# A change to a kernel

A Trainium2 kernel in Tile. Each change is traced through the code before it is run; then its result is given, and at the end why.

## The inputs

From the reference program:

~~~python
D_MODEL = 2048
BATCH = 1
SEQ = 512
DEPTH = 1
GRID_W = 64
CTX_LEN = 256
M_HEADS = 4
M_V = D_MODEL // 2
M_DV = M_V // M_HEADS
M_QK = M_V // 2
M_DQK = M_QK // M_HEADS
M_CHUNK = 64
R_W = D_MODEL // 2
R_N = 64
R_HEADS = R_W // R_N
R_LORA_W = 64
R_LORA_A = 64
R_LORA_G = 160
D_MIX = M_V + R_W
SPLIT_SIZES = (M_QK, M_QK, M_V, M_V, 4 * M_HEADS, R_W, R_W, R_W, 2 * R_LORA_W, 2 * R_LORA_A, R_LORA_G)
N_IN = 2 * M_QK + 2 * M_V + 4 * M_HEADS + 3 * R_W + 2 * R_LORA_W + 2 * R_LORA_A + R_LORA_G
D_FF = ((8 * D_MODEL // 3 + 255) // 256) * 256
NORM_EPS = 1e-6
GN_EPS = 64e-5
kernel_name = "hybrid_mlstm_rwkv7_prefix_dit_block"
_first_inputs = setup_inputs
_narrow_inputs = setup_inputs
~~~

The reference program's inputs, by name, type and shape:

~~~text
x: float32 [1, 512, 2048]
c: float32 [1, 2048]
ctx: float32 [1, 256, 2048]
c_ctx: float32 [2048]
w_mod: float32 [1, 2048, 12288]
b_mod: float32 [1, 12288]
g_norm1: float32 [1, 2048]
g_norm2: float32 [1, 2048]
w_in: float32 [1, 2048, 6576]
m_conv_w: float32 [1, 3, 1024]
m_conv_b: float32 [1, 1024]
m_gate_b: float32 [1, 4, 4]
m_norm_g: float32 [1, 1024]
r_w0: float32 [1, 2, 1024]
r_w_up: float32 [1, 2, 64, 1024]
r_a0: float32 [1, 2, 1024]
r_a_up: float32 [1, 2, 64, 1024]
r_g_up: float32 [1, 160, 1024]
r_k_k: float32 [1, 1024]
r_k_a: float32 [1, 1024]
r_r_k: float32 [1, 16, 64]
r_gn_w: float32 [1, 1024]
r_gn_b: float32 [1, 1024]
w_out: float32 [1, 2048, 2048]
f_w_up: float32 [1, 2048, 5632]
f_w_gate: float32 [1, 2048, 5632]
f_conv_w: float32 [1, 3, 3, 5632]
f_conv_b: float32 [1, 5632]
f_w_down: float32 [1, 5632, 2048]
g_final: float32 [2048]
~~~

## The kernel

This version passes the check below. Parts that the changes do not touch are left out, as marked.

~~~python
import math
import numpy as np
import concourse.bass as bass
import concourse.tile as tile
from concourse import mybir
F32 = mybir.dt.float32
F32R = mybir.dt.float32r
AF = mybir.ActivationFunctionType
ALU = mybir.AluOpType
PSUM = bass.MemoryType.PSUM
DRAM = bass.MemoryType.DRAM
P = 128
D = 2048
KT = D // P
NX = 512
NC_ = 256
# ... lines 17 to 20 left out
GF = 4
NG = FT // GF
MH = 4
DV = 256
NPAIR = 8
# ... lines 26 to 32 left out
T_MISC, T_LW, T_LA, T_R, T_KR, T_Q, T_K, T_O, T_LG = 0, 1, 2, 3, 11, 19, 23, 27, 35
# ... lines 34 to 42 left out
GCOL = {}
for _h in range(MH):
    GCOL[_h] = _h
    GCOL[32 + _h] = 4 + _h
    GCOL[64 + _h] = 8 + _h
# ... lines 48 to 54 stand in the diff
def body(tc, A, dbg=None):
    nc = tc.nc
    pe, dve, act, pool, sp = nc.tensor, nc.vector, nc.scalar, nc.gpsimd, nc.sync
    dbg = dbg or {}
    cnt = [0]
    def nm(s):
        cnt[0] += 1
        return f"{s}_{cnt[0]}"
    class Pool:
        def __init__(self, name, **kw):
            self.cm = tc.tile_pool(name=name, bufs=1, reuse_waits="tile", **kw)
            self.p = self.cm.__enter__()
        def __call__(self, tag, shape, bufs=1, dt=F32):
            return self.p.tile(list(shape), dt, tag=tag, name=nm(tag), bufs=bufs)
# ... lines 69 to 74 left out
    cst = Pool("cst")
    wp = Pool("wp")
    hp = Pool("hp")
    sm = Pool("sm")
    PB = {"acc": 2, "pre": 2, "ct": 1, "R": 3}
    def PS(tag, shape):
        return ps.tile(list(shape), F32, tag=tag, name=nm(tag), bufs=PB[tag])
    def DT(tag, shape, bufs=1):
        return dr.tile(list(shape), F32, tag=tag, name=nm(tag), bufs=bufs)
    def dump(name, ap):
        if name in dbg:
            sp.dma_start(dbg[name], ap)
    def cload(name, shape):
        t = cst("c_" + name, shape)
        sp.dma_start(t, A[name])
        return t
    rk = Pool("rk")
    rp = Pool("rp")
    cvec = rp("r_up", [P, KT, 2])
    sp.dma_start(cvec, A["cvec"])
    ones = cload("ones", [P, P])
    ctxv = [hp("H", [P, 8, NC_], 8) for _ in range(2)]
    for i in range(2):
        sp.dma_start(ctxv[i], A["ctxT"][:, 8 * i:8 * i + 8, :])
    selg = cload("selg", [P, 2])
    vecs = cload("vecs", [P, NV])
    ident = cload("ident", [P, P])
    bones = cload("bones", [P, P])
# ... lines 103 to 110 stand in the diff
        o = VO[name] + j
        return vecs[:, o:o + n]
    cpad = rp("r_kr", [P, KT, 32])
    pool.memset(cpad, 0.0)
    act.activation(cpad[:, :, 0:2], cvec, AF.Silu)
    csil = cst("csil", [P, KT])
    pool.tensor_copy(csil, cpad[:, :, 0])
    mod = cst("mod", [P, 96])
    modc = cst("modc", [P, 32])
    wm_tags = [("r_Gp", 2), ("r_KR", 1), ("r_BK", 1), ("t_X", 1), ("r_Gp", 2), ("t_Y", 1)]
    wm_i = [0]
    def ada_chunk(j):
        pt = PS("pre", [P, 512])
        def part(k, wm):
            c = k % 4
            pe.matmul(pt[32 * c:32 * c + 32, :], cpad[:, k, :], wm, start=k < 4, stop=k >= 12, tile_position=(0, 32 * c))
        for q in range(0, 8, 4):
            wm = hp("H", [P, 2, 2, 512], 8)
            sp.dma_start(wm, A["wmod"][j, q:q + 2].rearrange("q p g n -> p q g n"))
            for i in range(4):
                part(2 * q + i, wm[:, i // 2, i % 2, :])
            for i in range(2, 4):
                tg, nb = wm_tags[wm_i[0] % len(wm_tags)]
                wm_i[0] += 1
                wm = rp(tg, [P, 2, 512], nb)
                sp.dma_start(wm, A["wmod"][j, q + i])
                for g in range(2):
                    part(2 * (q + i) + g, wm[:, g, :])
        rs = sm("sq", [P, 512], 2)
        act.copy(rs, pt)
        pm = PS("R", [P, 4, 2])
        for i in range(4):
            pe.matmul(pm[:, i, :], rs[:, i * P:(i + 1) * P], selg, start=True, stop=True)
# ... lines 144 to 150 stand in the diff
        acc = sm("adacc", [P, 512], 2)
        for k in range(KT):
            wm = sm("am", [P, 512], 2)
            sp.dma_start(wm, A["wmod"][j, k // 2, :, k % 2, :])
            if k == 0:
                dve.tensor_scalar(acc, wm, csil[:, k:k + 1], None, ALU.mult)
            else:
                dve.scalar_tensor_tensor(acc, wm, csil[:, k:k + 1], acc, ALU.mult, ALU.add)
        late.append((j, acc))
    def ada_finish(j, acc):
        pm = PS("pre", [P, 4])
# ... lines 162 to 167 stand in the diff
        act.activation(dst, dst, AF.Exp, scale=-0.5)
        v = sm("sq", [P, 512], 2)
        dve.tensor_scalar(v[:, :n], src, scale, eps_ap, ALU.mult, ALU.add)
        dve.tensor_tensor(t[:, :n], dst, dst, ALU.mult)
        dve.scalar_tensor_tensor(t[:, :n], t[:, :n], -0.5, v[:, :n], ALU.mult, ALU.mult)
        dve.scalar_tensor_tensor(dst, t[:, :n], 1.5, dst, ALU.add, ALU.mult)
    def small_rsqrt(dst, src, scale, eps_ap, n, w):
        t = sm("srs" + w, [P, 8], 2)
        v = sm("srv" + w, [P, 8], 2)
        dve.tensor_scalar(v[:, :n], src, scale, eps_ap, ALU.mult, ALU.add)
        act.activation(t[:, :n], v[:, :n], AF.Ln)
        act.activation(dst, t[:, :n], AF.Exp, scale=-0.5)
# ... lines 180 to 191 stand in the diff
        act.activation(hi, t, AF.Identity, bias=sh)
        dve.scalar_tensor_tensor(lo, t, sh, hi.bitcast(F32), ALU.add, ALU.subtract)
    def split(t, hi, lo):
        act.copy(hi, t)
        dve.tensor_tensor(lo, t, hi.bitcast(F32), ALU.subtract)
    class HT:
        def __init__(self, n):
            self.n = n
            self.per = 4 * 512 // n
            self.hi, self.lo = [], []
            for _ in range(KT // self.per):
                for l in (self.hi, self.lo):
                    l.append(hp("H", [P, 4, 512], 8, F32R))
# ... lines 205 to 208 left out
        def h(self, k):
            return self._v(self.hi, k)
        def l(self, k):
            return self._v(self.lo, k)
    def modulated(src, rstd, gsc, sh, H, ks=range(KT)):
        for k in ks:
            t = sm("sq", [P, 512], 2)
            dve.scalar_tensor_tensor(t[:, :H.n], src(k), gsc[:, k:k + 1], rstd[:, :H.n], ALU.mult, ALU.mult)
            split_affine(t[:, :H.n], sh[:, k:k + 1], H.h(k), H.l(k))
    def wload(src, shape):
        with tc.high_priority(ahead_[0]):
            raw = wp("wraw", shape, 2)
# ... lines 221 to 227 stand in the diff
        if pt is None:
            pt = PS("acc", [P, 512])
        for half in range(2):
            hi, lo = wload(src[half], [P, 8, P])
            for k8 in range(8):
                k = half * 8 + k8
                pe.matmul(pt[:, :n], hi[:, k8, :], H.h(k), start=k == 0, stop=False)
                pe.matmul(pt[:, :n], hi[:, k8, :], H.l(k), start=False, stop=False)
                pe.matmul(pt[:, :n], lo[:, k8, :], H.h(k), start=False, stop=k == KT - 1)
        return pt
    def proj_cm(t, H):
        return proj(A["wcm"][t], H)
    def proj_tm(t, H, evac):
        ntt = H.n // P
        pts = [PS("acc", [P, 512]) for _ in range(ntt // 2)]
        for q in range(4):
            hi, lo = wload(A["wtm"][t, q], [P, 4, 256])
# ... lines 245 to 253 left out
        for tt in range(ntt):
# ... lines 255 to 269 left out
    rows_d = DT("rows_d", [2, MH, 4, NX])
    mlast = cst("mlast", [64, 2])
    tokb = cst("tokb", [P, 14, 8])
    em = cst("em", [P, 4, 8])
    RW = {0: slice(0, 4), 1: slice(32, 36)}
    def conv1d(pt, j, n, dst):
        act.activation(dst, pt[:, :n], AF.Identity, bias=V("cb", j), scale=V("cw", 8 + j))
        dve.scalar_tensor_tensor(dst[:, 1:n], pt[:, 0:n - 1], V("cw", j), dst[:, 1:n], ALU.mult, ALU.add)
        dve.scalar_tensor_tensor(dst[:, 0:n - 1], pt[:, 1:n], V("cw", 16 + j), dst[:, 0:n - 1], ALU.mult, ALU.add)
    def scan(out, d0, d1, init, op0, op1):
        dve.tensor_tensor_scan(out, d0, d1, init, op0, op1)
    def hslot(*sizes):
        t = hp("H", [P, 2048], 8)
        o = 0
        for z in sizes:
            yield t[:, o:o + z]
# ... lines 286 to 303 stand in the diff
            pe.transpose(pt[:, j, :], s, ident[0:64, 0:64])
        n = len(srcs)
# ... lines 306 to 357 stand in the diff
            act.copy(t[:, :n], pt[:, :n])
        else:
            act.activation(t[:, :n], pt[:, :n], fn)
        act.dma_start(dst, t[:, :n])
    def mlstm_v(h, H, dst):
        proj_tm(4 + h, H, lambda tt, s: keep(s, DV, dst[h, tt]))
    def mlstm_qk(i, H, dst):
# ... lines 365 to 379 stand in the diff
        pool.memset(va[:, :, DV:DV + 1], 1.0)
        sp.dma_start(nmask, A["nmask"])
        Em = {}
# ... lines 383 to 393 stand in the diff
                t0, t1 = (128 * j, NX) if d == 0 else (0, 128 * j + 128)
                ne = t1 - t0
                E = mid[:, 256 * d:256 * d + 256] if ne == 256 else big[:, pos[ne]:pos[ne] + ne]
                do = 128 * j - t0
                dg = E[:, do:do + 128]
                sp.dma_start(dg, rows_d[d, h, j:j + 1, 128 * j:128 * j + 128].to_broadcast([P, 128]))
                dve.scalar_tensor_tensor(dg, dg, tokb[:, 2 + j, dh:dh + 1], nmask[:, d, :], ALU.add, ALU.add)
                act.activation(dg, dg, AF.Exp)
                if t1 - t0 > 128:
                    jj, a0, a1 = (j + 1, 128 * j + 128, NX) if d == 0 else (j - 1, 0, 128 * j)
                    og = E[:, a0 - t0:a1 - t0]
                    sp.dma_start(og, rows_d[d, h, jj:jj + 1, a0:a1].to_broadcast([P, a1 - a0]))
                    act.activation(og, og, AF.Exp, bias=tokb[:, 6 + j, dh:dh + 1])
                Em[(d, 2 + j)] = (E, t0)
        sp.dma_start(qTx, qx_d[h])
        sp.dma_start(kTx[:, NC_:NC_ + NX], kx_d[h])
        sp.dma_start(va[:, :, 0:DV], vx_d[h].rearrange("a p v -> p a v"))
        if h == 0:
# ... lines 412 to 418 stand in the diff
                n = E.shape[-1]
                dve.scalar_tensor_tensor(E, pS[:, t0:t0 + n], QS, E, ALU.mult, ALU.mult)
        ssq = sm("m_ssq", [P, 4], 2)
        for tt in range(4):
# ... lines 423 to 429 stand in the diff
                    pe.matmul(pn, E[:, 128 * tt - t0:128 * tt - t0 + 128], (vc[:, j, :] if j < 2 else va[:, j - 2, :]), start=i == 0, stop=i == len(use) - 1)
                act.activation(dn[:, d:d + 1], pn[:, 256:257], AF.Abs)
# ... lines 432 to 453 stand in the diff
    lw = {}
    la = {}
    Mst = DT("Mst", [NPAIR, 2, P, 64])
    v_d = {"c": DT("v_c", [4, 2, P, 256]), "x": DT("v_x", [4, 4, P, 256])}
    class Unit:
        pass
    def vproj(p, H, seg):
        proj_tm(p, H, lambda tt, s: keep(s, 256, v_d[seg][p, tt]))
    def pair_shared(p, seg):
        n = NX if seg == "x" else NC_
        s = K()
        s.kr = rp("r_kr", [P, NX])
        s.kk = rp("r_kk", [P, NX])
        sp.dma_start(s.kr[:, :n], kr_d[seg][p])
        act.activation(s.kk[:, :n], s.kr[:, :n], AF.Copy, scale=V("rkk", p))
        sq = sm("sq", [P, 512], 2)
        act.activation(sq[:, :n], s.kk[:, :n], AF.Square)
        pn = PS("pre", [P, 512])
        pe.matmul(pn[:, :n], bones, sq[:, :n], start=True, stop=True)
        act.activation(sq[:, :n], pn[:, :n], AF.Ln, bias=BK12)
        act.activation(sq[:, :n], sq[:, :n], AF.Exp, scale=-0.5)
        dve.tensor_tensor(s.kk[:, :n], s.kk[:, :n], sq[:, :n], ALU.mult)
        if seg == "x":
            s.r = rp("r_r", [P, NX])
            sp.dma_start(s.r, r_d[p])
        s.up = rp("r_up", [P, 2, 2, P])
        sp.dma_start(s.up, A["rup"][p])
        return s
    def prep(p, s, seg, d=None):
# ... lines 483 to 495 left out
        for j, (pt, t, vn) in enumerate(((pw, sg, "w0"), (pa, a, "a0"))):
# ... lines 497 to 502 left out
        cum = rp("r_cum", [P, NX])
# ... lines 504 to 508 left out
        for d in dirs:
            rev = slice(None, None, -1) if d else slice(None)
# ... lines 511 to 520 left out
        act.activation(E2, cum, AF.Exp, scale=EH)
# ... lines 522 to 560 left out
        us = []
# ... lines 562 to 567 left out
    def tsolve(units):
        X = rp("t_X", [64, 32, 32], 1)
        Y = rp("t_Y", [64, 32, 32], 1)
        so = DT("ts_o", [2, 64, 32, 32], 4)
        off = [0, 32]
        def blocks(u, b):
            bs = slice(32 * b, 32 * b + 32)
            for g in range(u.nch // 4):
                q = u.p0 + b * u.q + 8 * g
                yield slice(q, q + 8), u.G_d[u.c0 // 4 + g, bs, :, :, bs].rearrange("s c h t -> (c h) s t")
        for u in units:
            u.q, u.p0, u.so = 2 * u.nch, off[u.d], so
            off[u.d] += 2 * u.q
            for b in range(2):
                for ps_, g in blocks(u, b):
                    sp.dma_start((X if u.d == 0 else Y)[ps_], g)
        assert off == [32, 64]
        dve.tensor_copy(X[32:64], Y[32:64].rearrange("p s t -> p t s"))
        T1 = rp("t_T", [64, 256], 1)
        x = X
        dve.memset(x.rearrange("p s t -> p (s t)")[:, 0:1024:33], 1.0)
        for t in range(30, 0, -1):
            m = 31 - t
            w = T1[:, 0:t * m].rearrange("p (s t) -> p s t", t=m)
            dve.tensor_tensor(w, x[:, 0:t, t:t + 1].to_broadcast([64, t, m]), x[:, t:t + 1, t + 1:32].to_broadcast([64, t, m]), ALU.mult)
            dve.tensor_tensor(x[:, 0:t, t + 1:32], x[:, 0:t, t + 1:32], w, ALU.add)
        act.copy(Y, x.rearrange("p s t -> p t s"))
        sp.dma_start(so[0], X)
        sp.dma_start(so[1], Y)
        for u in units:
            for b in range(2):
                for ps_, g in blocks(u, b):
                    sp.dma_start(g, (X if u.d == 0 else Y)[ps_])
    def chain_load(u, tt):
# ... lines 602 to 610 left out
        sp.dma_start(o.UV[64:128], v_d[u.seg][u.p // 2, tt, :, po:po + 128].rearrange("(b t) v -> t b v", b=2))
        fwd = u.d == 0
        fa, fb = (slice(0, 32), slice(32, 64)) if fwd else (slice(32, 64), slice(0, 32))
        XT = rk("t_XT", [64, 4, 32], 2)
        q = u.p0 + (0 if fwd else u.q) + 4 * tt
        sp.dma_start(XT[fa], u.so[1 if fwd else 0, q:q + 4].rearrange("a s t -> s a t"))
        pw = PS("ct", [64, 256])
# ... lines 618 to 620 left out
        ws = XT.rearrange("s a t -> s (a t)")
        act.copy(ws[fb], pw[fb, 0:128])
        for i in range(4):
            pe.matmul(px[fa, 32 * i:32 * i + 32], ws[fb, 32 * i:32 * i + 32], o.G[fb, i // 2, i % 2, fb], start=True, stop=True)
# ... lines 625 to 637 stand in the diff
        ci = c % 2
        UV = o.UV[:, ci, :]
        bank = PS("R", [P, 4, P])
        pR, pU, pM = (bank[:, i, :] for i in range(3))
        pU = pU[0:64]
        H2 = [slice(64 * h, 64 * h + 64) for h in range(2)]
        pe.matmul(pR[0:kc], o.KB[:, ci, 0:kc], u.M, start=True, stop=False, skip_group_check=True)
        for h, hs in enumerate(H2):
            pe.matmul(pR[0:64, hs], o.G[64:128, ci, h, 0:64], UV[64:128, hs], start=False, stop=True, skip_group_check=True)
        Rs = rk("r_Rs", [64, P], 2)
        act.copy(Rs, pR[0:64])
        for h, hs in enumerate(H2):
            pe.matmul(pU[:, hs], o.G[0:64, ci, h, 0:64], Rs[:, hs], start=False, stop=True, skip_group_check=True)
        act.copy(UV[0:64], pU)
        if not (x and last):
            pe.matmul(pM, o.KB[:, ci, kc:kc + 128], UV, start=not x, stop=True, skip_group_check=True)
# ... lines 654 to 671 stand in the diff
                ops.append((tt, chain_load(u, tt)))
# ... lines 673 to 679 stand in the diff
        dve.tensor_tensor(kd, kd, s.r, ALU.mult)
        rk2 = rk("r_rk2", [P, 2], 2)
        pool.tensor_scalar(rk2, bones2, V("rrk", p), None, ALU.mult)
        pb = PS("pre", [P, 4, 2])
        for tt in range(4):
            pe.matmul(pb[:, tt, :], kd[:, 128 * tt:128 * tt + 128], rk2, start=True, stop=True)
        bo = rk("r_bo", [P, 8], 6)
        act.copy(bo, pb.rearrange("p a b -> p (a b)"))
# ... lines 688 to 702 stand in the diff
        small_rsqrt(rs, mu, 1.0 / 64, BGN, 8, "r")
        dve.tensor_tensor(g4(y), g4(y), b8(rs), ALU.mult)
# ... lines 705 to 711 stand in the diff
        gs = sq.rearrange("p a b -> p (a b)")
        sp.dma_start(gs, g_d[p])
        pt = PS("ct", [P, 512])
        for tt in range(4):
            pe.transpose(pt[:, 128 * tt:128 * tt + 128], y[:, tt, :], ident)
        dve.scalar_tensor_tensor(gs, pt, V("gnb", p), gs, ALU.add, ALU.mult)
        sp.dma_start(yT[p], gs)
        dump(f"y{p}", gs)
    def half_cm(t, H, half, pt):
        hi, lo = wload(A["wcm"][t][half], [P, 8, P])
        for k8 in range(8):
            k = half * 8 + k8
            f = dict(stop=k8 == 7, skip_group_check=True)
            pe.matmul(pt, hi[:, k8, :], H.h(k), start=k8 == 0, **f)
            pe.matmul(pt, hi[:, k8, :], H.l(k), start=False, **f)
            pe.matmul(pt, lo[:, k8, :], H.h(k), start=False, **f)
    def half_tm(t, H, half, pt):
        for q in range(2 * half, 2 * half + 2):
            hi, lo = wload(A["wtm"][t, q], [P, 4, 256])
            for k4 in range(4):
                k = q * 4 + k4
                for tt in range(2):
                    o = pt[:, tt * 256:tt * 256 + 256]
                    xs = slice(tt * P, tt * P + P)
                    f = dict(stop=k % 8 == 7, skip_group_check=True)
                    pe.matmul(o, H.h(k)[:, xs], hi[:, k4, :], start=k % 8 == 0 and tt == 0, **f)
                    pe.matmul(o, H.l(k)[:, xs], hi[:, k4, :], start=False, **f)
                    pe.matmul(o, H.h(k)[:, xs], lo[:, k4, :], start=False, **f)
    ctx_plan = [("r_G", 6, ("cm", T_LW, T_LA))]
# ... lines 741 to 751 stand in the diff
                act.copy(d, pt)
            else:
                for i, t in enumerate(ts):
                    pt = PS("acc", [P, 512])
                    half_cm(t, H, 0, pt[:, 0:NC_])
                    act.copy(d[:, i * NC_:i * NC_ + NC_], pt[:, 0:NC_])
            part.append(d)
        return part
    def ctx_finish(H, part):
        for d, (_, _, (kind, *ts)) in zip(part, ctx_plan):
            if kind == "tm":
                pt = PS("acc", [P, 512])
                half_tm(ts[0], H, 1, pt)
                t = ev()
# ... lines 766 to 771 stand in the diff
                half_cm(T, H, 1, pt)
                t = ev()
                dve.tensor_tensor(t[:, 0:NC_], pt, d[:, i * NC_:i * NC_ + NC_], ALU.add)
                if T in (T_LW, T_LA):
                    q, tag, f = (lw, "w", AF.Tanh) if T == T_LW else (la, "a", AF.Copy)
                    q["c"] = rk("r_l" + tag, [P, NX], 1)[:, 0:NC_]
                    act.activation(q["c"], t[:, 0:NC_], f)
                elif T >= T_K:
                    conv1d(t[:, 0:NC_], 4 + T - T_K, NC_, t[:, NC_:2 * NC_])
# ... lines 781 to 787 stand in the diff
        ks = slice(8 * half, 8 * half + 8)
        for j in range(2 * half, 2 * half + 2):
            ada_chunk(j)
            ada_chunk(4 + j)
        for i, t in enumerate((mod, modc)):
            dve.scalar_tensor_tensor(gsc[:, ks, i], t[:, 16 + 8 * half:24 + 8 * half], 1.0, V("g1", 8 * half, 8), ALU.add, ALU.mult)
        if half == 0:
            Hc = HT(NC_)
# ... lines 796 to 810 stand in the diff
        pm = proj_cm(T_MISC, Hx)
        lg = [sm("am", [P, NX], 2) for _ in range(2)]
        act.activation(lg[1], pm, AF.Sigmoid)
        keep(pm, NX, mi_d["x"])
        act.activation(lg[0], proj_cm(T_LG, Hx), AF.Sigmoid)
        for p in range(NPAIR):
            gu = ev()[:, 0:2 * P].rearrange("p (a b) -> p a b", b=P)
            sp.dma_start(gu, A["rgup"][p])
            pg = PS("acc", [P, 512])
# ... lines 820 to 826 left out
        keep(proj_cm(T_R + p, Hx), NX, r_d[p])
    def x_head(h):
        mlstm_qk(h, Hx, qx_d)
        mlstm_qk(4 + h, Hx, kx_d)
# ... lines 831 to 871 stand in the diff
            x_pair(p + 1)
        if p == 0:
            for i, (t, q) in enumerate((("w", lw), ("a", la))):
                q["x"] = rk("r_l" + t, [P, NX], 1)
# ... lines 876 to 889 stand in the diff
    Hm = HT(NX)
    def mix(k):
        t = ev()
        sp.dma_start(t, hmT[k] if k < 8 else yT[k - 8])
        split(t, Hm.h(k), Hm.l(k))
    def out_half(m, half):
        pt = PS("acc", [P, 512])
        hi, lo = wload(A["wout"][m][half], [P, 8, P])
        for k8 in range(8):
            k = half * 8 + k8
            pe.matmul(pt, hi[:, k8, :], Hm.h(k), start=k8 == 0, stop=False)
            pe.matmul(pt, hi[:, k8, :], Hm.l(k), start=False, stop=False)
            pe.matmul(pt, lo[:, k8, :], Hm.h(k), start=False, stop=k8 == 7)
        return pt
    for k in range(8):
        mix(k)
    for m in range(KT):
        t = xload(m)
# ... lines 908 to 914 stand in the diff
    rk.close()
    gsc2 = cst("gsc2", [P, KT])
    dve.scalar_tensor_tensor(gsc2, mod[:, 64:80], 1.0, V("g2", 0, 16), ALU.add, ALU.mult)
    fp = Pool("fp")
    x1 = fp("x1", [P, KT, NX])
    for m in range(KT):
        sp.dma_start(x1[:, m, :], x1_d[m])
# ... lines 922 to 928 stand in the diff
    sp.dma_start(fvec, A["fvec"])
    up = [fp(f"upad{i}", [P, GH + 2, GW + 2]) for i in range(2)]
    for t in up:
        pool.memset(t, 0.0)
    def ff_tile(f):
        pu = proj(A["wup"][f], H2)
        u = up[f % 2]
        act.copy(u[:, 1:GH + 1, 1:GW + 1], pu.rearrange("p (a b) -> p a b", b=GW))
        pg = proj(A["wgate"][f], H2)
        cv = fp("f_cv", [P, GH, GW], 2)
        dve.tensor_scalar(cv, u[:, 0:GH, 0:GW], fvec[:, f, 0:1], fvec[:, f, 9:10], ALU.mult, ALU.add)
        for tap in range(1, 9):
            a, b = divmod(tap, 3)
            dve.scalar_tensor_tensor(cv, u[:, a:a + GH, b:b + GW], fvec[:, f, tap:tap + 1], cv, ALU.mult, ALU.add)
# ... lines 943 to 955 left out
    for g in range(NG):
        for f in range((g + 1) * GF, min((g + 1) * GF + ahead, FT)):
            ff[f] = ff_tile(f)
        for m2 in range(0, KT, 2):
            hi, lo = wload(A["wdn"][g, m2 // 2], [P, 2, GF, P])
            for m in range(2):
                pt = PS("acc", [P, 512])
                for k in range(GF):
                    th, tl = ff[g * GF + k]
                    pe.matmul(pt, hi[:, m, k, :], th, start=k == 0, stop=False)
                    pe.matmul(pt, hi[:, m, k, :], tl, start=False, stop=False)
                    pe.matmul(pt, lo[:, m, k, :], th, start=False, stop=k == GF - 1)
                xm = x1[:, m2 + m, :]
# ... lines 969 to 975 stand in the diff
        sp.dma_start(A["out"][m], t)
    for q in (fp, sm, hp, wp, cst):
        q.close()
    ps_cm.__exit__(None, None, None)
    dr_cm.__exit__(None, None, None)
def pack(I):
    f = np.float32
    c_ = np.ascontiguousarray
    tr = lambda w: c_(w.T.reshape(KT, P, -1).transpose(1, 0, 2))
    ch = lambda v: v.reshape(-1, P).T
    o = {}
    o["xT"] = tr(I["x"][0])
    o["ctxT"] = tr(I["ctx"][0])
    o["cvec"] = c_(np.stack([I["c"][0], I["c_ctx"]]).reshape(2, KT, P).transpose(2, 1, 0))
# ... lines 990 to 1056 left out
    rs = np.ones((P, NX + 1), f)
# ... lines 1058 to 1060 left out
def kernel(**inputs):
# ... lines 1062 to 1066 left out
    A = {k[3:]: nc.dram_tensor(k, v.shape, mybir.dt.from_np(v.dtype), kind="ExternalInput").ap() for k, v in arrays.items()}
    A["out"] = nc.dram_tensor("out_0", (KT, P, NX), F32, kind="ExternalOutput").ap()
# ... lines 1069 to 1073 left out
~~~

## The check

Each version is built for the chip and then run in the instruction-level simulator with its race detector on. The run must end, and the outputs must be finite and agree with the reference within bounds. A version can fail by a data race, a semaphore race, a deadlock, NaN or inf, wrong values, a read of memory that it has not written, or a refusal by the build. The simulator fills memory that was never written with NaN and refuses most reads of bytes that still belong to an earlier tile. Tile gives a tile its slot at its first write; tiles of one tag take their slots in the order in which the code first writes them, while other ready work may be reordered; a deadlock over slots is found when the kernel is built. The race detector takes semaphore waits and drains, with what follows from them, as order. Queue order serves between TensorE's matmuls and transposes, except in the row-tile case below; on another engine it does not order a compute instruction's write after an earlier compute instruction's read, whatever the distance. It also counts as data races, when nothing orders them, two engines on one PSUM bank and 32-partition quadrant, reads included; two matmuls from different row tiles of one tiling mode into one bank and quadrant; and two Pool instructions in which different Q7 cores both read or both write the same 16 partitions, the cores being counted from each operand's start partition. A wait on an engine's compute instruction covers its earlier compute instructions. Most reads of SBUF or PSUM bytes last written under another tensor's name are refused, padding included.

## Change 1, to the kernel above

~~~diff
--- before.py
+++ after.py
@@ -48,7 +48,10 @@
     GCOL[96 + _h] = 12 + _h
 LGCOL = [c for c in range(P) if c not in GCOL][:32]
 AHEAD = 3000
-AHEAD_X = 0
+AHEAD_X = 3000
+NEARLY = 2
+SPLIT_X = 1
+CTX_AT = (2, 4)
 TCOPT = dict(schedule_with_timeline_sim=True)
 class K:
     pass
@@ -103,8 +106,8 @@
     gmask = cload("gmask", [P, 2, P])
     reset = cload("reset", [P, NX + 1])
     bones2 = cload("bones2", [P, 2])
-    bconst = cst("bconst", [P, 4])
-    for j, v in enumerate((1.0, 1e-6, 1e-12, 64e-5)):
+    bconst = cst("bconst", [P, 5])
+    for j, v in enumerate((1.0, 1e-6, 1e-12, 64e-5, 0.0)):
         pool.memset(bconst[:, j:j + 1], v)
     B1, BN, BK12, BGN = (bconst[:, j:j + 1] for j in range(4))
     def V(name, j=0, n=1):
@@ -144,7 +147,7 @@
         for i, t in enumerate((mod, modc)):
             dve.tensor_tensor(t[:, 4 * j:4 * j + 4], pm[:, :, i], V("bmod", 4 * j, 4), ALU.add)
     late = []
-    ahead_ = [AHEAD]
+    ahead_ = [AHEAD, 1]
     def ada_late(j):
         while len(late) >= 2:
             ada_finish(*late.pop(0))
@@ -162,6 +165,8 @@
         for i in range(4):
             pe.matmul(pm[:, i:i + 1], acc[:, i * P:(i + 1) * P], ones[:, 0:1], start=True, stop=True)
         dve.tensor_tensor(mod[:, 4 * j:4 * j + 4], pm, V("bmod", 4 * j, 4), ALU.add)
+    def ev():
+        return sm("ev", [P, 512], 3)
     def rsqrt_big(dst, src, scale, eps_ap, n):
         t = sm("ev", [P, 512], 3)
         act.activation(dst, src, AF.Ln, bias=eps_ap, scale=scale)
@@ -180,12 +185,23 @@
         dve.tensor_tensor(t[:, :n], dst, dst, ALU.mult)
         dve.scalar_tensor_tensor(t[:, :n], t[:, :n], -0.5, v[:, :n], ALU.mult, ALU.mult)
         dve.scalar_tensor_tensor(dst, t[:, :n], 1.5, dst, ALU.add, ALU.mult)
-    def rstd_of(r, load, n):
+    def rstd_of(r, load, n, acc=False):
         pt = PS("pre", [P, 512])
-        for k in range(KT):
-            sq = sm("sq", [P, 512], 2)
-            act.activation(sq[:, :n], load(k), AF.Square)
-            pe.matmul(pt[:, :n], ones, sq[:, :n], start=k == 0, stop=k == KT - 1)
+        if acc:
+            su = ev()
+            for k in range(KT):
+                if k == 0:
+                    act.activation(su[:, :n], load(k), AF.Square)
+                    continue
+                sq = sm("sq", [P, 512], 2)
+                act.activation(sq[:, :n], load(k), AF.Square)
+                dve.tensor_tensor(su[:, :n], su[:, :n], sq[:, :n], ALU.add)
+            pe.matmul(pt[:, :n], ones, su[:, :n], start=True, stop=True)
+        else:
+            for k in range(KT):
+                sq = sm("sq", [P, 512], 2)
+                act.activation(sq[:, :n], load(k), AF.Square)
+                pe.matmul(pt[:, :n], ones, sq[:, :n], start=k == 0, stop=k == KT - 1)
         rsqrt_big(r[:, :n], pt[:, :n], 1.0 / D, BN, n)
         return r
     def split_affine(t, sh, hi, lo):
@@ -221,7 +237,9 @@
             sp.dma_start(raw, src)
             hi = wp("whi", shape, 2, F32R)
             lo = wp("wlo", shape, 2, F32R)
-            split(raw, hi, lo)
+            n = shape[1] // ahead_[1]
+            for i in range(0, shape[1], n):
+                split(raw[:, i:i + n], hi[:, i:i + n], lo[:, i:i + n])
         return hi, lo
     def proj(src, H, pt=None):
         n = H.n
@@ -286,18 +304,23 @@
             o += z
         assert o <= 2048
     def gates(seg, n):
-        mi, t, lf, z4 = hslot(NX, NX, NX, NX)
-        lf, z4 = lf[0:64], z4[0:64]
+        mi, T = (rk("r_y", [P, NX], 2) for _ in range(2))
+        lf, b = (sm("adacc", [P, NX], 2)[0:64] for _ in range(2))
+        t, mm = T[64:128], T[0:64]
         sp.dma_start(mi[:, :n], mi_d[seg])
         act.activation(mi[:, :n], mi[:, :n], AF.Identity, bias=V("gb"))
-        act.activation(t[64:128, :n], mi[64:128, :n], AF.Abs)
-        act.activation(t[64:128, :n], t[64:128, :n], AF.Exp, scale=-1.0)
-        act.activation(t[64:128, :n], t[64:128, :n], AF.Ln, bias=B1[64:128])
-        dve.scalar_tensor_tensor(lf[:, :n], mi[64:128, :n], 0.0, t[64:128, :n], ALU.min, ALU.subtract)
-        b1, b2, mm, ext = (a[0:64] for a in hslot(NX, NX, NX, NC_ + 1))
-        for a in (z4, mm, b1, b2):
-            pool.memset(a, 0.0)
-        return mi, lf, z4, b1, b2, mm, ext
+        act.activation(t[:, :n], mi[64:128, :n], AF.Abs)
+        act.activation(t[:, :n], t[:, :n], AF.Exp, scale=-1.0)
+        act.activation(t[:, :n], t[:, :n], AF.Ln, bias=B1[64:128])
+        dve.scalar_tensor_tensor(lf[:, :n], mi[64:128, :n], 0.0, t[:, :n], ALU.min, ALU.subtract)
+        pool.memset(mm, 0.0)
+        pool.memset(b, 0.0)
+        return mi[0:64], lf, b, mm
+    def after_key(d, dst, lf, mi):
+        rev = slice(None) if d else slice(None, None, -1)
+        scan(dst[:, rev], bconst[RW[d], 4:5].to_broadcast(list(dst.shape)), lf[:, rev], 0.0, ALU.add, ALU.add)
+        dve.tensor_tensor(dst, dst, lf, ALU.subtract)
+        dve.tensor_tensor(dst, dst, mi, ALU.add)
     def to_tok(cols, srcs):
         pt = PS("pre", [P, 8, 64])
         for j, s in enumerate(srcs):
@@ -306,52 +329,37 @@
         for d in range(2):
             act.copy(tokb[:, cols:cols + n, 4 * d:4 * d + 4], pt[:, 0:n, 32 * d:32 * d + 4])
     def gates_ctx():
-        mi, lf, z4, b3, _, mm, ext = gates("c", NC_)
+        mi, lf, b3, mm = gates("c", NC_)
         for d in range(2):
             r = RW[d]
             rev = slice(None, None, -1) if d else slice(None)
-            irev = slice(None) if d else slice(None, None, -1)
             m = mm[r, 0:NC_]
             scan(m[:, rev], lf[r, 0:NC_][:, rev], mi[r, 0:NC_][:, rev], 0.0, ALU.add, ALU.max)
             e = NC_ - 1 if d == 0 else 0
             dve.tensor_copy(mlast[r, 0:1], m[:, e:e + 1])
-            x = ext[r, 0:NC_ + 1]
-            dve.memset(x[:, NC_:NC_ + 1] if d == 0 else x[:, 0:1], 0.0)
-            o = x[:, 0:NC_] if d == 0 else x[:, 1:NC_ + 1]
-            scan(o[:, irev], z4[r, 0:NC_], lf[r, 0:NC_][:, irev], 0.0, ALU.add, ALU.add)
-            ex = x[:, 1:NC_ + 1] if d == 0 else x[:, 0:NC_]
-            dve.tensor_tensor(b3[r, 0:NC_], mi[r, 0:NC_], ex, ALU.add)
+            after_key(d, b3[r, 0:NC_], lf[r, 0:NC_], mi[r, 0:NC_])
         to_tok(0, [b3[:, 0:128], b3[:, 128:256]])
     def gates_x():
-        mi, lf, z4, b1, b2, mm, ext = gates("x", NX)
-        cum = list(hslot(NX, NX, NX, NX))
+        mi, lf, b2, mm = gates("x", NX)
         for d in range(2):
             r = RW[d]
             rev = slice(None, None, -1) if d else slice(None)
-            irev = slice(None) if d else slice(None, None, -1)
             m = mm[r]
             scan(m[:, rev], lf[r][:, rev], mi[r][:, rev], mlast[r, 0:1], ALU.add, ALU.max)
             for j in range(4):
                 bs = slice(128 * j, 128 * j + 128)
                 ts_ = slice(128 * j, NX) if d == 0 else slice(0, 128 * j + 128)
-                cj = cum[j][r]
+                cj = sm("am", [P, NX], 2)[r]
                 o, a = cj[:, ts_], lf[r, ts_]
                 n = o.shape[-1]
-                scan(o[:, rev], z4[r, 0:n], a[:, rev], 0.0, ALU.add, ALU.add)
-                dve.tensor_tensor(b1[r, bs], mi[r, bs], cj[:, bs], ALU.subtract)
+                scan(o[:, rev], bconst[r, 4:5].to_broadcast([4, n]), a[:, rev], 0.0, ALU.add, ALU.add)
+                after_key(d, b2[r, bs], lf[r, bs], mi[r, bs])
+                dve.tensor_tensor(mi[r, bs], mi[r, bs], cj[:, bs], ALU.subtract)
                 dve.tensor_tensor(o, o, m[:, ts_], ALU.subtract)
-                x = ext[r, 0:129]
-                dve.memset(x[:, 128:129] if d == 0 else x[:, 0:1], 0.0)
-                q = x[:, 0:128] if d == 0 else x[:, 1:129]
-                scan(q[:, irev], z4[r, 0:128], lf[r, bs][:, irev], 0.0, ALU.add, ALU.add)
-                ex = x[:, 1:129] if d == 0 else x[:, 0:128]
-                dve.tensor_tensor(b2[r, bs], mi[r, bs], ex, ALU.add)
                 sp.dma_start(rows_d[d, :, j, ts_], o)
-        to_tok(2, [q[:, 128 * j:128 * j + 128] for q in (b1, b2) for j in range(4)])
+        to_tok(2, [q[:, 128 * j:128 * j + 128] for q in (mi, b2) for j in range(4)])
         to_tok(10, [mm[:, 128 * j:128 * j + 128] for j in range(4)])
         act.activation(em, tokb[:, 10:14, :], AF.Exp, scale=-1.0)
-    def ev():
-        return sm("ev", [P, 512], 3)
     def keep(pt, n, dst, fn=None):
         t = ev()
         if fn is None:
@@ -365,15 +373,29 @@
         t = ev()
         conv1d(proj_cm(T_Q + i, H), i, H.n, t[:, :H.n])
         sp.dma_start(dst[i % 4], t[:, :H.n])
-    def mlstm_head(h):
-        qTx, kTx, vc = hslot(NX, NC_ + NX, 2 * 257)
-        va, mid, nmask = hslot(4 * 257, NX, 2 * P)
-        hn, *sos = hslot(4 * DV, NX, NX)
-        bigs = list(hslot(1024, 1024))
-        Es = list(hslot(NX, NX, NX, NX))
-        vc, va = (t.rearrange("p (a v) -> p a v", v=257) for t in (vc, va))
-        hn = hn.rearrange("p (a v) -> p a v", v=DV)
-        nmask = nmask.rearrange("p (a v) -> p a v", v=P)
+    def mlstm_head(h, early):
+        if early:
+            nps = "pre"
+            qTx, mid = rp("r_kr", [P, NX]), rp("r_kk", [P, NX])
+            kt = rp("r_KR", [P, 1024])
+            kTx, t = kt[:, 0:NC_ + NX], kt[:, NC_ + NX:]
+            hns = [rp("r_kd", [P, 2, DV], 2) for _ in range(2)]
+            va, vc = rp("r_Gp", [P, 4, 257], 2), rp("r_E1", [P, 2, 257])
+            nmask = rp("r_up", [P, 2, P])
+            bigs = [rp("r_BK", [P, 1024]), rp("r_Gp", [P, 1024], 2)]
+            Es = [rp(g, [P, NX]) for g in ("r_sg", "r_a", "r_cum", "r_t1")]
+        else:
+            nps = "acc"
+            qk, mid, t = hslot(2 * NX + NC_, NX, DV)
+            qTx, kTx = qk[:, 0:NX], qk[:, NX:]
+            hn = qk[:, 0:4 * DV].rearrange("p (a v) -> p a v", v=DV)
+            hns = [hn[:, 0:2], hn[:, 2:4]]
+            va, vc, nmask = hslot(4 * 257, 2 * 257, 2 * P)
+            vc, va = (a.rearrange("p (a v) -> p a v", v=257) for a in (vc, va))
+            nmask = nmask.rearrange("p (a v) -> p a v", v=P)
+            bigs = list(hslot(1024, 1024))
+            Es = list(hslot(NX, NX, NX, NX))
+        hn = [a[:, i] for a in hns for i in range(2)]
         sp.dma_start(kTx[:, 0:NC_], kc_d[h])
         sp.dma_start(vc[:, :, 0:DV], vc_d[h].rearrange("a p v -> p a v"))
         pool.memset(vc[:, :, DV:DV + 1], 1.0)
@@ -383,11 +405,11 @@
         for d in range(2):
             dh = 4 * d + h
             base = 0 if d == 0 else 3
-            for c in range(2):
-                E = Es[2 * d + c]
-                sp.dma_start(E, rows_d[d, h, base:base + 1, :].to_broadcast([P, NX]))
-                act.activation(E, E, AF.Exp, bias=tokb[:, c, dh:dh + 1])
-                Em[(d, c)] = (E, 0)
+            E = Es[2 * d]
+            sp.dma_start(E, rows_d[d, h, base:base + 1, :].to_broadcast([P, NX]))
+            for c in (1, 0):
+                act.activation(Es[2 * d + c], E, AF.Exp, bias=tokb[:, c, dh:dh + 1])
+                Em[(d, c)] = (Es[2 * d + c], 0)
             big = bigs[d]
             pos = {512: 0, 384: 512, 128: 896}
             for j in range(4):
@@ -412,7 +434,7 @@
             dump("q0", qTx)
             dump("k0", kTx[:, NC_:])
         for j in range(6):
-            pS = PS("acc", [P, 512])
+            pS = PS("pre", [P, 512])
             pe.matmul(pS, kTx[:, 128 * j:128 * j + 128], qTx, start=True, stop=True)
             for d in range(2):
                 E, t0 = Em[(d, j)]
@@ -423,7 +445,7 @@
             nums = []
             dn = sm("m_dn", [P, 2], 2)
             for d in range(2):
-                pn = PS("acc", [P, 257])
+                pn = PS(nps, [P, 257])
                 use = [0, 1] + [2 + j for j in range(4) if (j <= tt if d == 0 else j >= tt)]
                 for i, j in enumerate(use):
                     E, t0 = Em[(d, j)]
@@ -432,22 +454,19 @@
                 nums.append(pn)
             dve.tensor_tensor(dn, dn, em[:, tt, h::4], ALU.max)
             dve.reciprocal(dn, dn)
-            t = ev()[:, 0:DV]
             act.activation(t, nums[0][:, 0:DV], AF.Copy, scale=dn[:, 0:1])
-            dve.scalar_tensor_tensor(hn[:, tt, :], nums[1][:, 0:DV], dn[:, 1:2], t, ALU.mult, ALU.add)
-            act.activation(t, hn[:, tt, :], AF.Square, accum_out=ssq[:, tt:tt + 1])
-        if h == 0:
-            dump("hmraw0", hn)
+            dve.scalar_tensor_tensor(hn[tt], nums[1][:, 0:DV], dn[:, 1:2], t, ALU.mult, ALU.add)
+            act.activation(t, hn[tt], AF.Square, accum_out=ssq[:, tt:tt + 1])
         rs = sm("m_rs", [P, 4], 2)
         small_rsqrt(rs, ssq, 1.0 / DV, BN, 4, "m")
         for tt in range(4):
-            dve.tensor_scalar(hn[:, tt, :], hn[:, tt, :], rs[:, tt:tt + 1], None, ALU.mult)
+            dve.tensor_scalar(hn[tt], hn[tt], rs[:, tt:tt + 1], None, ALU.mult)
         for half in range(2):
-            so = sos[half]
+            so = rp("r_r", [P, NX]) if early else ev()
             sp.dma_start(so, so_d[2 * h + half])
-            pt = PS("acc", [P, 512])
+            pt = PS(nps, [P, 512])
             for tt in range(4):
-                pe.transpose(pt[:, 128 * tt:128 * tt + 128], hn[:, tt, 128 * half:128 * half + 128], ident)
+                pe.transpose(pt[:, 128 * tt:128 * tt + 128], hn[tt][:, 128 * half:128 * half + 128], ident)
             dve.scalar_tensor_tensor(so, pt, V("mng", 2 * h + half), so, ALU.mult, ALU.mult)
             sp.dma_start(hmT[2 * h + half], so)
             dump(f"hm{2 * h + half}", so)
@@ -625,13 +644,13 @@
         dve.tensor_copy(o.G[fa, :, :, fb], px[fa].rearrange("p (c h t) -> p c h t", h=2, t=32))
         return o
     def chain_init(u):
-        u.M = rk(f"r_M{u.d}", [P, P], 2)
+        u.M = rk(f"r_M{u.d}", [P, P], 4)
         pool.memset(u.M, 0.0)
         if u.seg == "x":
             for h in range(2):
                 hs = slice(64 * h, 64 * h + 64)
                 sp.dma_start(u.M[hs, hs], Mst[u.p, u.d, hs, :])
-            u.y = rk(f"r_y{u.d}", [P, 4, 128], 2)
+            u.y_d = DT("yr_d", [4, P, 128], 16)
     def chain_step(u, o, c, last):
         x = u.seg == "x"
         kc = 128 if x else 64
@@ -654,18 +673,20 @@
         if x:
             for h, hs in enumerate(H2):
                 pe.matmul(pR[64:128, hs], o.G[:, ci, h, 64:128], UV[:, hs], start=False, stop=True, skip_group_check=True)
-            act.copy(u.y[64 * (c % 2):64 * (c % 2) + 64, c // 2, :], pR[64:128])
+            act.copy(o.y[64 * ci:64 * ci + 64], pR[64:128])
             if last:
                 return
         for hs in H2:
             dve.scalar_tensor_tensor(u.M[hs, hs], u.M[hs, hs], u.gC[hs, u.c0 + c:u.c0 + c + 1], pM[hs, hs], ALU.mult, ALU.add)
             if last:
                 sp.dma_start(Mst[u.p, u.d, hs, :], u.M[hs, hs])
-    def chain(us):
+    def chain(us, mid):
         for u in us:
             chain_init(u)
         n = us[0].nch // 2
         for i in range(n):
+            if i == n // 2:
+                mid()
             ops = []
             for u in us:
                 tt = i if u.d == 0 else n - 1 - i
@@ -673,7 +694,12 @@
             for j in range(2):
                 for u, (tt, o) in zip(us, ops):
                     c = 2 * tt + (j if u.d == 0 else 1 - j)
+                    if u.seg == "x" and j == 0:
+                        o.y = rk("r_yt", [P, 128], 4)
                     chain_step(u, o, c, i == n - 1 and j == 1)
+            for u, (tt, o) in zip(us, ops):
+                if u.seg == "x":
+                    sp.dma_start(u.y_d[tt], o.y)
     def bonus(p, uf, ub, s):
         kd = uf.kd
         dve.tensor_tensor(kd, kd, ub.kd, ALU.add)
@@ -688,15 +714,16 @@
         return bo
     def finalize_pair(p, uf, ub, bo):
         po = (p % 2) * 128
-        y = uf.y
+        y, sq = (rk("r_y", [P, 4, 128], 2) for _ in range(2))
+        for t, u in ((y, uf), (sq, ub)):
+            sp.dma_start(t, u.y_d.rearrange("a p v -> p a v"))
         g4 = lambda t: t.rearrange("p a (h c) -> p (a h) c", h=2)
         b8 = lambda t: t[:, :, None].to_broadcast([P, 8, 64])
-        dve.tensor_tensor(y, y, ub.y, ALU.add)
+        dve.tensor_tensor(y, y, sq, ALU.add)
         mu = rk("r_mu", [P, 8], 2)
         dve.tensor_reduce(mu, g4(y), mybir.AxisListType.X, ALU.add)
         dve.tensor_scalar(mu, mu, 1.0 / 64, None, ALU.mult)
         dve.tensor_tensor(g4(y), g4(y), b8(mu), ALU.subtract)
-        sq = ub.y
         act.activation(sq, y, AF.Square)
         dve.tensor_reduce(mu, g4(sq), mybir.AxisListType.X, ALU.add)
         rs = rk("r_rs", [P, 8], 1)
@@ -705,7 +732,7 @@
         gw = rk("r_gw", [P, P], 1)
         sp.dma_start(gw, A["gnw"][:, 128 * p:128 * p + 128].to_broadcast([P, P]))
         dve.tensor_tensor(y, y, gw[:, None, :].to_broadcast([P, 4, P]), ALU.mult)
-        vt = ub.y
+        vt = sq
         sp.dma_start(vt, v_d["x"][p // 2, :, :, po:po + 128].rearrange("a p v -> p a v"))
         dve.tensor_tensor(g4(vt), g4(vt), b8(bo), ALU.mult)
         dve.tensor_tensor(y, y, vt, ALU.add)
@@ -741,11 +768,11 @@
     for p in range(0, NPAIR, 2):
         ctx_plan += [(("r_KB", "r_G")[p // 2 % 2], 6, ("tm", p // 2)), (("r_KB", "r_G")[p // 2 % 2], 6, ("cm", T_KR + p, T_KR + p + 1))]
     ctx_plan += [("r_G", 6, ("cm", T_MISC)), ("r_KB", 6, ("cm", T_K, T_K + 1)), ("r_KB", 6, ("cm", T_K + 2, T_K + 3))]
-    ctx_plan += [(f"r_y{h % 2}", 2, ("tm", 4 + h)) for h in range(MH)]
+    ctx_plan += [(("r_y", "am")[h // 2], 2, ("tm", 4 + h)) for h in range(MH)]
     def ctx_half(H):
         part = []
         for tag, bufs, (kind, *ts) in ctx_plan:
-            d = rk(tag, [P, 512], bufs)
+            d = (sm if tag == "am" else rk)(tag, [P, 512], bufs)
             if kind == "tm":
                 pt = PS("acc", [P, 512])
                 half_tm(ts[0], H, 0, pt)
@@ -766,6 +793,7 @@
                 dve.tensor_tensor(t, pt, d, ALU.add)
                 dst = v_d["c"][ts[0]] if ts[0] < 4 else vc_d[ts[0] - 4]
                 sp.dma_start(dst.rearrange("a p v -> p a v"), t.rearrange("p (a v) -> p a v", v=256))
+                yield
                 continue
             for i, T in enumerate(ts):
                 pt = PS("acc", [P, 512])[:, 0:NC_]
@@ -781,7 +809,12 @@
                     sp.dma_start(kc_d[T - T_K], t[:, NC_:2 * NC_])
                 else:
                     sp.dma_start(mi_d["c"] if T == T_MISC else kr_d["c"][T - T_KR], t[:, 0:NC_])
+            yield
     rc = rstd_of(rp("r_r", [P, 512]), lambda k: ctxv[k // 8][:, k % 8, :], NC_)
+    def xload(k):
+        t = ev()
+        sp.dma_start(t, A["xT"][:, k, :])
+        return t
     gsc = cst("gsc", [P, KT, 2])
     Hc = None
     for half in range(2):
@@ -796,15 +829,47 @@
         modulated(lambda k: ctxv[k // 8][:, k % 8, :], rc, gsc[:, :, 1], modc[:, 0:16], Hc, range(8 * half, 8 * half + 8))
         if half == 0:
             part = ctx_half(Hc)
-    ctx_finish(Hc, part)
-    def xload(k):
-        t = ev()
-        sp.dma_start(t, A["xT"][:, k, :])
-        return t
-    rx = rstd_of(sm("adacc", [P, 512], 2), xload, NX)
+            rx = rstd_of(sm("adacc", [P, 512], 2), xload, NX, True)
+    solve_q, chain_q = [], []
+    fin_q = []
+    def do_finalize():
+        while fin_q:
+            p, us, bo = fin_q.pop(0)
+            finalize_pair(p, us[0], us[1], bo)
+    def do_chain(n=1):
+        if len(chain_q) >= n:
+            job = [t for _ in range(n) for t in chain_q.pop(0)]
+            chain([u for _, us, _ in job for u in us], do_finalize)
+            fin_q.extend(t for t in job if t[2] is not None)
+    def do_solve():
+        if solve_q:
+            job = solve_q.pop(0)
+            tsolve([u for _, us, _ in job for u in us])
+            chain_q.append(job)
+    def ctx_job(p):
+        do_chain()
+        job = []
+        for pp in range(p, p + 2):
+            s = pair_shared(pp, "c")
+            job.append((pp, prep(pp, s, "c"), None))
+        do_solve()
+        solve_q.append(job)
+    def x_job(p):
+        if p < 2:
+            do_chain()
+        else:
+            do_chain(2)
+        s = pair_shared(p, "x")
+        us = prep(p, s, "x", 0) + prep(p, s, "x", 1)
+        job = [(p, us, bonus(p, us[0], us[1], s))]
+        do_solve()
+        solve_q.append(job)
+    for i, _ in enumerate(ctx_finish(Hc, part)):
+        if i in CTX_AT:
+            ctx_job(2 * CTX_AT.index(i))
+    ahead_[:] = AHEAD_X, SPLIT_X
     Hx = HT(NX)
     modulated(xload, rx, gsc[:, :, 0], mod[:, 0:16], Hx)
-    ahead_[0] = AHEAD_X
     def x_first():
         for i, (T, f) in enumerate(((T_LW, AF.Tanh), (T_LA, None))):
             keep(proj_cm(T, Hx), NX, l_d[i], f)
@@ -831,41 +896,13 @@
         mlstm_v(h, Hx, vx_d)
         for i in range(2 * h, 2 * h + 2):
             keep(proj_cm(T_O + i, Hx), NX, so_d[i], AF.Sigmoid)
-    solve_q, chain_q = [], []
-    def do_chain(n=1):
-        if len(chain_q) >= n:
-            job = [t for _ in range(n) for t in chain_q.pop(0)]
-            chain([u for _, us, _ in job for u in us])
-            for p, us, bo in job:
-                if bo is not None:
-                    finalize_pair(p, us[0], us[1], bo)
-    def do_solve():
-        if solve_q:
-            job = solve_q.pop(0)
-            tsolve([u for _, us, _ in job for u in us])
-            chain_q.append(job)
-    def ctx_job(p):
-        do_chain()
-        job = []
-        for pp in range(p, p + 2):
-            s = pair_shared(pp, "c")
-            job.append((pp, prep(pp, s, "c"), None))
-        do_solve()
-        solve_q.append(job)
-    def x_job(p):
-        if p < 2:
-            do_chain()
-        else:
-            do_chain(2)
-        s = pair_shared(p, "x")
-        us = prep(p, s, "x", 0) + prep(p, s, "x", 1)
-        job = [(p, us, bonus(p, us[0], us[1], s))]
-        do_solve()
-        solve_q.append(job)
     x_first()
-    for p in range(0, NPAIR, 2):
+    for p in range(2 * len(CTX_AT), NPAIR, 2):
         ctx_job(p)
-        ada_late(8 + p // 2)
+    gates_ctx()
+    gates_x()
+    for j in range(4):
+        ada_late(8 + j)
     x_pair(0)
     for p in range(NPAIR):
         if p + 1 < NPAIR:
@@ -876,14 +913,16 @@
                 sp.dma_start(q["x"], l_d[i])
         x_job(p)
         ada_late(12 + p)
+    do_solve()
     for h in range(MH):
         x_head(h)
-    do_solve()
-    do_chain(2)
-    gates_ctx()
-    gates_x()
-    for h in range(MH):
-        mlstm_head(h)
+        if h == NEARLY - 1:
+            do_chain(2)
+            do_finalize()
+            for i in range(NEARLY):
+                mlstm_head(i, True)
+    for h in range(NEARLY, MH):
+        mlstm_head(h, False)
     assert not chain_q and not solve_q
     while late:
         ada_finish(*late.pop(0))
@@ -908,7 +947,7 @@
         pt = out_half(m, 0)
         dve.scalar_tensor_tensor(t, pt, mod[:, 32 + m:33 + m], t, ALU.mult, ALU.add)
         sp.dma_start(x1_d[m], t)
-    ahead_[0] = AHEAD
+    ahead_[:] = AHEAD, 1
     for k in range(8, 16):
         mix(k)
     rp.close()
@@ -922,7 +961,7 @@
         pt = out_half(m, 1)
         dve.scalar_tensor_tensor(x1[:, m, :], pt, mod[:, 32 + m:33 + m], x1[:, m, :], ALU.mult, ALU.add)
     dump("x1", x1)
-    r2 = rstd_of(ev(), lambda k: x1[:, k, :], NX)
+    r2 = rstd_of(sm("adacc", [P, 512], 2), lambda k: x1[:, k, :], NX, True)
     H2 = HT(NX)
     modulated(lambda k: x1[:, k, :], r2, gsc2, mod[:, 48:64], H2)
     fvec = fp("fvec", [P, FT, 10])
@@ -969,7 +1008,7 @@
                 dve.scalar_tensor_tensor(xm, pt, mod[:, 80 + m2 + m:81 + m2 + m], xm, ALU.mult, ALU.add)
         for f in range((g + 1) * GF + ahead, min((g + 2) * GF, FT)):
             ff[f] = ff_tile(f)
-    r3 = rstd_of(ev(), lambda k: x1[:, k, :], NX)
+    r3 = rstd_of(sm("adacc", [P, 512], 2), lambda k: x1[:, k, :], NX, True)
     for m in range(KT):
         t = fp("xt", [P, NX], 2)
         dve.scalar_tensor_tensor(t, x1[:, m, :], V("gf", m), r3, ALU.mult, ALU.mult)
~~~

### Trace

1. Hunks in order.
- Constants: `AHEAD_X` 3000, `NEARLY`, `SPLIT_X`, `CTX_AT`.
- `bconst` grows to 5 columns, the last 0.0.
- `ahead_` becomes a list of two. `ev` moves up.
- `rstd_of` gains an accumulating branch: `ev` tile `su`, one matmul into `pre`.
- `wload` splits in pieces of `shape[1] // ahead_[1]`.
- `gates*` leave `hslot` for `r_y` (2), `adacc` (2), `am` (2); `after_key` is new.
- `mlstm_head` gets `early`: tiles from `rp`, PSUM tag `pre`; otherwise repacked `hslot`s. One row load serves both context tiles.
- Chain: `r_M*` 4 slots, output tile `r_yt` (4), DRAM `yr_d` (16), a `mid` callback.
- `finalize_pair` reloads y from DRAM into `r_y`.
- `ctx_plan` puts four partials in `r_y` and `am`; `ctx_finish` is a generator with context jobs inside.
- Order: gates before the pairs, two early heads, `rx` moved into the half loop, `r2`/`r3` in `adacc`.

2. `rstd_of(..., acc=True)` with `xload`. Ev slots: `load(0)` takes one, `su` one, `load(1)` the third. At k=2 the tile of `load(0)` is free once its Square has run. Does holding `su` starve the ring? The slots come from a free set, so two remain to rotate; `t` in `rsqrt_big` takes one of those. `su` is fully written at k=0 on `[:, :n]` before the add. The `ones` matmul sums the 128 partitions, the same total as 16 matmuls. For `r2` and `r3`, `load` uses x1 and `adacc` is free after `while late`.

3. Ctx partials. Plan indices: 0 `r_G`; 1, 2 `r_KB`; 3, 4 `r_G`; 5, 6 `r_KB`; 7, 8, 9 `r_G`; 10, 11 `r_KB`; 12, 13 `r_y`; 14, 15 `am`. That is six, six, two and two, equal to the slot counts. Does a job inside the generator need a held slot? At i=2 `ctx_job(0)` finds `chain_q` empty; at i=4 `ctx_job(2)` also finds it empty and solves job 0. So no `chain_load` runs before index 15. `am` has no printed user between `ctx_half` and index 15. Lines 483 to 495 of `prep` are left out and cannot be checked.

4. Data for these jobs: `ctx_job(0)` reads `kr_d["c"][0]` and `[1]`, written at index 2; lw and la come at index 0. `ctx_job(2)` reads 2 and 3, written at index 4. The yield follows the writes. The remaining jobs start at `2 * len(CTX_AT)` = 4, then 6. `cpad` in `r_kr` had its last readers in the ada chunks, and `cvec` in `r_up` before them.

5. `adacc`: `rx` holds one slot until `modulated(xload, rx, ...)`. `gates_ctx` and `gates_x` come later and take `lf` and `b` each time; `ada_late(8)` follows. `ada_late` pops until fewer than two are pending, so two slots serve. In the printed calls the j values still run 8 to 19.

6. `gates`: T holds mm on partitions 0 to 63 and t on 64 to 127. `scalar_tensor_tensor(lf, mi[64:128], 0.0, t)`: both SBUF inputs start at 64, one quadrant, as the Trainium skill's VectorE page asks. Both Pool memsets start at partition 0, so each core keeps its own partitions. `to_tok` transposes 64 rows: mi is loaded on all rows, b and mm are memset, so nothing unwritten is read.

7. `after_key`, d=0: reversed scan gives S[i] = sum of lf from i to the end; subtracting lf leaves the sum after i, which was `ext[1:]`. For d=1 the forward scan gives the sum before i. The zero operand is `bconst[RW[d], 4:5]`, rows 0:4 or 32:36, the same start as lf, and column 4 is written by the loop over five values. In `gates_x`, `mi[r, bs]` is overwritten after both `after_key` and the m scan have read it; the blocks are disjoint. `cj` is written on `ts_`, which contains `bs` for j=0 (0:512 or 0:128) and for j=3 (384:512 or 0:512).

8. Can the new H use block? Hx fills all eight slots, and gates no longer ask for H. The late heads follow `x_head(3)`, so their four slots come free. Sizes: 1280+512+256 = 2048; 1028+514+256 = 1798; both satisfy the assert.

9. Late head overlap: hn is `qk[:, 0:1024]` over qTx and part of kTx. All six score matmuls precede the first hn write in code, and both names are views of one tile, so the write after read is tracked. `t` is its own 256 columns.

10. Early head. `kt`: 768 for kTx, 256 for t = DV. `va` and `bigs[1]` take the two `r_Gp` slots; hns take two `r_kd`. Head 1 reuses them after head 0, with no cyclic need. The ones columns of va and vc are memset and the rest comes by DMA. In `pre`, pS pairs finish first, then two pn per tt fill both slots and are freed by the two reads of `nums`; the transposes follow. vx, qx and so for heads 0 and 1 were written by `x_head(0)` and `x_head(1)`, which run before at h=1. gates ran long before.

11. `Es`: `for c in (1, 0)` writes Es[2d+1] from E first, then E in place. The raw rows survive until their last read.

12. Chain. Queue: after finish, chain_q=[c0], solve_q=[c2]. Jobs 4 and 6 chain c0 and c2; x0 and x1 chain c4 and c6; x3 chains x0 with x1; x5 chains x2 with x3; x7 chains x4 with x5; x6 with x7 goes after h=1. Before x5, bo 0 to 4 live: five. At x5 the mid call frees 0 and 1; at most five of six slots. The mid call runs at i=2 of 4, when fin_q holds the previous job only, whose y_d is complete.

13. `o.y` is made at j=0; j=0 and j=1 write halves ci and 1-ci, then the DMA stores all 128 partitions. Four units need four `r_yt` slots per trip, exactly what exists, and the stores free them. y_d: 8 pairs times 2 = 16 tiles. On the last step the copy precedes `return`. `finalize_pair` reads all four tt. sq is then reused for Square, vt and gs, each after its reader.

14. Space: rk loses 4 × 2048 bytes of `r_y0`/`r_y1` and gains 2 × 2048, 4 × 512 and four more M slots of 512: equal. rp grows by 16 bytes per `r_Gp` slot and, if `r_E1` was 512 wide, by 8 there, before padding. The total cannot be formed.

15. Priority: `AHEAD_X` moves wload work earlier, but first writes per tag keep code order, so the `wraw`/`whi`/`wlo` rings hold. `SPLIT_X` 1 and the second entry 1 keep whole-tile splits.

16. Weighing. No printed line gives a fault. The riskiest new access is `finalize_pair` reading `u.y_d`, now through DRAM; it is closed by `sp.dma_start(u.y_d[tt], o.y)` on every trip, with 16 separate tiles. The residual risks are hidden `prep` tags and the small growth of rp. The forecast is a pass.

Verdict before the run: it passes the check (chance of passing: 75 in 100).

### Result

The version passed the check.

## Why change 1 passed

A near version produced NaN or inf:

~~~text
NonfiniteError: y_d_32_128 has 65536 nan elements, 100%
~~~

From that version to this one:

~~~diff
--- before.py
+++ after.py
@@ -919,4 +919,5 @@
         if h == NEARLY - 1:
             do_chain(2)
+            do_finalize()
             for i in range(NEARLY):
                 mlstm_head(i, True)
~~~

Finalization was split from its chain. `do_chain` now passes `do_finalize` as `mid`; `chain` calls it at `if i == n // 2`, and only afterwards does `fin_q.extend(...)` add the job just chained. So each x job is finalized by a later chain: pairs 0 and 1 during the chain of 2 and 3, pairs 2 and 3 during that of 4 and 5, pairs 4 and 5 during that of 6 and 7. Pairs 6 and 7 have no later chain.

The explicit `do_finalize()` after `do_chain(2)` at `h == NEARLY - 1` drains them. The closing `assert not chain_q and not solve_q` does not look at `fin_q`, so the builder would not notice an omission.

The near version lacks exactly that call. `sp.dma_start(yT[p], gs)` is then never issued for p = 6 and 7, and `mix(14)` and `mix(15)` load `yT[6]` and `yT[7]` unwritten. The message reports 65536 elements, all NaN, which equals 128 × 512, one such tile. The declaration of `yT` is left out, so `y_d_32_128` is likely one of these; the reloaded buffer has tag `yr_d`. The rule comes from the check's text and the message: never-written memory holds NaN. On a chip the bytes would be stale (not run).

The trace in hindsight. Step 12 came closest: its queue order recounts correctly, with x6 and x7 chained last and `fin_q` holding only the previous job at the mid call. It stopped before asking who finalizes 6 and 7, and never cited the added `do_finalize()`. Step 16 named the `u.y_d` reload as riskiest and missed that drain. Steps 3 and 16 leave `prep`, whose lines are partly left out, open, and step 14 leaves the space total open; the pass settles both for the build and simulator.

To carry over. When a change defers work to a queue drained inside the next job, follow the queue to its last entry and find the line that drains it before its result is read.
